# A change to a kernel

A Trainium2 kernel in Tile. Each change is traced through the code before it is run; then its result is given, and at the end why.

## The inputs

From the reference program:

~~~python
D_MODEL = 1024
BATCH = 1
SEQ = 512
DEPTH = 2
SB_HEADS = 4
SB_HEAD_DIM = 128
SB_WIDTH = SB_HEADS * SB_HEAD_DIM
SB_BLOCK = 128
SSM_D_INNER = 3 * D_MODEL // 2
SSM_HEAD_DIM = 64
SSM_HEADS = SSM_D_INNER // SSM_HEAD_DIM
SSM_GROUPS = 8
SSM_STATE = 128
SSM_CONV = 4
SSM_CHUNK = 128
SSM_CONV_DIM = SSM_D_INNER + 2 * SSM_GROUPS * SSM_STATE
FFN_HIDDEN = 2816
NORM_EPS = 1e-6
DT_MIN = 1e-3
DT_MAX = 1e-1
IN_WIDTH = 3 * SB_WIDTH + SSM_D_INNER + SSM_CONV_DIM + SSM_HEADS + 2 * D_MODEL
IN_SPLITS = (
    SB_WIDTH,
    2 * SB_WIDTH,
    3 * SB_WIDTH,
    3 * SB_WIDTH + SSM_D_INNER,
    3 * SB_WIDTH + SSM_D_INNER + SSM_CONV_DIM,
    3 * SB_WIDTH + SSM_D_INNER + SSM_CONV_DIM + SSM_HEADS,
    3 * SB_WIDTH + SSM_D_INNER + SSM_CONV_DIM + SSM_HEADS + D_MODEL,
)
kernel_name = "hybrid_stickbreaking_mamba2_macaron"
_drawn_inputs = setup_inputs
def setup_inputs(seed: int = 0) -> dict:
    key = jax.random.key(seed)
    ks = jax.random.split(key, 24)
    def dense(k, shape, fan_in):
        return jax.random.normal(k, shape, jnp.float32) * (fan_in ** -0.5)
    def gain(k, width):
        return 1.0 + 0.02 * jax.random.normal(k, (DEPTH, width), jnp.float32)
    dt = jnp.exp(jax.random.uniform(ks[8], (DEPTH, SSM_HEADS), jnp.float32,
                                    minval=math.log(DT_MIN), maxval=math.log(DT_MAX)))
    dt_bias = dt + jnp.log(-jnp.expm1(-dt))
    a_log = jnp.log(jax.random.uniform(ks[9], (DEPTH, SSM_HEADS), jnp.float32, minval=1.0, maxval=16.0))
    return {
        "x": jax.random.normal(ks[0], (BATCH, SEQ, D_MODEL), jnp.float32),
        "ffn1_norm": gain(ks[1], D_MODEL),
        "ffn1_w_up": dense(ks[2], (DEPTH, D_MODEL, 2 * FFN_HIDDEN), D_MODEL),
        "ffn1_w_down": dense(ks[3], (DEPTH, FFN_HIDDEN, D_MODEL), FFN_HIDDEN),
        "mix_norm": gain(ks[4], D_MODEL),
        "w_in": dense(ks[5], (DEPTH, D_MODEL, IN_WIDTH), D_MODEL),
        "conv_w": dense(ks[6], (DEPTH, SSM_CONV, SSM_CONV_DIM), SSM_CONV),
        "conv_b": 0.02 * jax.random.normal(ks[7], (DEPTH, SSM_CONV_DIM), jnp.float32),
        "dt_bias": dt_bias,
        "a_log": a_log,
        "d_skip": 1.0 + 0.02 * jax.random.normal(ks[10], (DEPTH, SSM_HEADS), jnp.float32),
        "ssm_norm": gain(ks[11], SSM_D_INNER),
        "w_branch_sb": dense(ks[12], (DEPTH, SB_WIDTH, D_MODEL), SB_WIDTH),
        "w_branch_ssm": dense(ks[13], (DEPTH, SSM_D_INNER, D_MODEL), SSM_D_INNER),
        "w_out": dense(ks[14], (DEPTH, D_MODEL, D_MODEL), D_MODEL),
        "ffn2_norm": gain(ks[15], D_MODEL),
        "ffn2_w_up": dense(ks[16], (DEPTH, D_MODEL, 2 * FFN_HIDDEN), D_MODEL),
        "ffn2_w_down": dense(ks[17], (DEPTH, FFN_HIDDEN, D_MODEL), FFN_HIDDEN),
        "final_norm": 1.0 + 0.02 * jax.random.normal(ks[18], (D_MODEL,), jnp.float32),
    }
def setup_inputs(seed=0):
    import zlib
    import numpy as np
    out = dict(_drawn_inputs(seed))
    spreads = {}
    factors = {'ffn1_norm': 4.034,
     'conv_b': 2.958,
     'd_skip': 7.104,
     'ssm_norm': 4.299,
     'ffn2_norm': 5.583,
     'final_norm': 2.906}
    for name, (base, spread) in spreads.items():
        noise = np.random.default_rng([zlib.crc32(name.encode()), seed]).standard_normal(out[name].shape)
        drawn = base * np.exp(spread * noise) if base else spread * noise
        out[name] = __import__('jax').numpy.asarray(drawn.astype(out[name].dtype))
    for name, factor in factors.items():
        out[name] = (out[name] * factor).astype(out[name].dtype)
    return out
~~~

## The kernel

This version passes the check below. Parts that the changes do not touch are left out, as marked.

~~~python
from contextlib import ExitStack
import concourse.bass as bass
import concourse.tile as tile
from concourse import mybir
from concourse.masks import make_identity
F32 = mybir.dt.float32
F32R = mybir.dt.float32r
I32 = mybir.dt.int32
AF = mybir.ActivationFunctionType
ALU = mybir.AluOpType
PSUM = bass.MemoryType.PSUM
DRAM = bass.MemoryType.DRAM
ENGINES = {mybir.EngineType.PE, mybir.EngineType.Activation, mybir.EngineType.DVE, mybir.EngineType.Pool}
P = 128
SEQ = 512
NT = SEQ // P
DM = 1024
KB = DM // P
DEPTH = 2
SBH = 4
SBW = SBH * P
DIN = 1536
GROUPS = 8
HPG = 3
HD = 64
GW = HPG * HD
HEADS = GROUPS * HPG
FFN = 2816
FB = FFN // P
SLICES = ((0, 8), (8, 16), (16, 22))
EPS = 1e-6
KCONV = 4
OFF_Q, OFF_K, OFF_V = 0, SBW, 2 * SBW
OFF_Z = 3 * SBW
OFF_X = OFF_Z + DIN
OFF_B = OFF_X + DIN
OFF_C = OFF_B + GROUPS * P
OFF_DT = OFF_C + GROUPS * P
OFF_GS = OFF_DT + HEADS
OFF_GM = OFF_GS + DM
G_FFN1, G_MIX, G_FFN2, G_FIN = 0, 8, 16, 24
G_SSM = 32
G_DTB = 44
G_ALOG = G_DTB + 1
G_D = G_ALOG + 1
NPAR = G_D + HEADS
GROUP_ORDER = (3, 4, 0, 1, 2)
EARLY = 6
GATE_AT = {1: "gs", 3: "gm"}
MERGE_ORDER = tuple(range(EARLY, KB)) + tuple(range(EARLY))
NCONV = GROUPS * 4 * (KCONV + 1)
def group_cols(g):
    x0, z0 = OFF_X + g * GW, OFF_Z + g * GW
    b0, c0 = OFF_B + g * P, OFF_C + g * P
    return (list(range(x0, x0 + GW)) + list(range(z0, z0 + GW))
            + list(range(b0, b0 + P)) + list(range(c0, c0 + P)))
def ssm_rows():
    rows = []
    for p in range(GROUPS // 2):
        a, b = 2 * p * GW, (2 * p + 1) * GW
        rows += list(range(a, a + P)) + list(range(b, b + P))
        rows += list(range(a + P, a + GW)) + list(range(b + P, b + GW))
    return rows
def qkv_order():
    yield from (("q", 0), ("k", 0), ("q", 1), ("k", 1), ("v", 0), ("v", 1))
    for h in range(2, SBH):
        yield from (("q", h), ("k", h), ("v", h))
        if h == SBH - 2:
            yield "dt", None
def unit_order(layer):
    def ffn(f):
        for s, (j0, j1) in enumerate(SLICES):
            for j in range(j0, j1):
                yield (layer, f, "gate", j), KB
                yield (layer, f, "up", j), KB
            for m in range(KB):
                yield (layer, f, "down", s, m), j1 - j0
# ... lines 78 to 80 left out
    for g in range(GROUPS):
        for i, c in enumerate(GROUP_ORDER):
            yield (layer, "grp", g, c), KB
            if g < EARLY and i in GATE_AT:
                yield (layer, GATE_AT[i], g), KB
    for m in range(EARLY, KB):
        yield (layer, "gs", m), KB
        yield (layer, "gm", m), KB
    for m in MERGE_ORDER[:2]:
        yield (layer, "bsb", m), SBH
    for i, m in enumerate(MERGE_ORDER):
        yield (layer, "bssm", m, 0), 6
        yield (layer, "bssm", m, 1), 6
# ... lines 94 to 98 left out
def all_units():
    table, off = {}, 0
    for layer in range(DEPTH):
        for key, n in unit_order(layer):
            table[key] = (off, n)
            off += n * P * P
    return table, off
class Builder:
    LOOK = 2
    AHEAD = 4
    PITCH = 5
    ROOM = 3
    SPARE = 2
    def __init__(self, ctx, tc, xT, wflat, par, taps, out):
        self.tc, self.nc = tc, tc.nc
        self.ctx = ctx
        self.xT, self.wflat, self.par, self.taps, self.out = xT, wflat, par, taps, out
        self.units, _ = all_units()
        self.keys = list(self.units)
        self.pos = 0
        self.raw, self.loaded = [], []
        self.count = 0
        self.side = []
        self.xd = None
    def name(self, s):
        self.count += 1
        return f"{s}_{self.count}"
    def t(self, pool, shape, tag, dtype=F32, bufs=None):
        return pool.tile(list(shape), dtype, tag=tag, name=self.name(tag), bufs=bufs)
    def spawn(self, gen, wait=0):
        self.side.append([gen, wait])
    def tick(self):
        for task in list(self.side):
            task[1] -= 1
            if task[1] <= 0:
                try:
                    task[1] = next(task[0])
                except StopIteration:
                    self.side.remove(task)
    def flush(self):
        while self.side:
            self.tick()
    def take(self, tag):
        while not self.room[tag]:
            yield 1
        self.room[tag] -= 1
        return self.t(self.mp, [P, SEQ], tag, bufs=self.ROOM)
    def give(self, *tags):
        for tag in tags:
            self.room[tag] += 1
    def fetch(self, i):
        off, n = self.units[self.keys[i]]
        raw = self.t(self.wraw, [P, KB * P], "wraw")
        self.nc.sync.dma_start(raw[:, :n * P], self.wflat[off:off + n * P * P].rearrange("(p f) -> p f", p=P))
        self.raw.append(raw)
    def convert(self, i):
        nc = self.nc
        key = self.keys[i]
        n = self.units[key][1] * P
        raw, self.raw[i] = self.raw[i], None
        hi = self.t(self.wsp, [P, KB * P], "whi", F32R)
        lo = self.t(self.wsp, [P, KB * P], "wlo", F32R)
        nc.scalar.copy(hi[:, :n], raw[:, :n])
        yield 2
        nc.vector.tensor_tensor(lo[:, :n], raw[:, :n], hi[:, :n].bitcast(F32), op=ALU.subtract)
        self.loaded[i] = (hi, lo)
    def ahead(self):
        last = len(self.keys) - 1
        while len(self.loaded) <= min(self.pos + self.LOOK, last):
            i = len(self.loaded)
            while len(self.raw) <= i:
                self.fetch(len(self.raw))
            self.loaded.append(None)
            self.spawn(self.convert(i))
        while len(self.raw) <= min(self.pos + self.AHEAD, last) and len(self.raw) - len(self.loaded) < 2:
            self.fetch(len(self.raw))
    def unit(self, *key):
        assert self.keys[self.pos] == key, (self.keys[self.pos], key)
        self.ahead()
        w = self.loaded[self.pos]
        assert w is not None, key
        self.loaded[self.pos] = None
        self.pos += 1
        return w
    def mm3(self, ps, a, b, start, stop, **kw):
        mm = self.nc.tensor.matmul
        mm(ps, a[0], b[0], start=start, stop=False, **kw)
        mm(ps, a[1], b[0], start=False, stop=False, **kw)
        mm(ps, a[0], b[1], start=False, stop=stop, **kw)
    def dense(self, ps, w, rhs, k0, k1, start=True, stop=True, each=None):
        for k in range(k0, k1):
            ks = slice((k - k0) * P, (k - k0 + 1) * P)
            self.mm3(ps, (w[0][:, ks], w[1][:, ks]), rhs[k], start and k == k0, stop and k == k1 - 1)
            if each is not None:
                next(each, None)
            self.tick()
    def product(self, rhs, *key):
        ps = self.t(self.pmm, [P, SEQ], "mm")
        self.dense(ps, self.unit(*key), rhs, 0, self.units[key][1])
        return ps
    def project(self, *key, swap=False, aside=False):
        ps = self.t(self.pa, [P, SEQ], "pa") if aside else self.t(self.pmm, [P, SEQ], "mm")
        w, normed = self.unit(*key), self.normed
        if swap and not normed and self.scaled_blocks >= KB // 2:
            new = []
            each = self.swapped(new)
            for _ in range(len(self.hx)):
                next(each)
            self.dense(ps, w, self.h, 0, KB, each=each)
            self.h, self.normed = new, True
        else:
            self.dense(ps, w, self.h, 0, KB)
        return ps, normed
    def swapped(self, new):
        nc = self.nc
        for k in range(KB):
            hi, lo = self.hx[k] if k < len(self.hx) else self.pair(self.hp, ("hhi", "hlo"))
            new.append((hi, lo))
            nc.scalar.copy(hi, self.tt[k])
            nc.vector.tensor_tensor(lo, self.tt[k], hi.bitcast(F32), op=ALU.subtract)
            yield
    def scale_blocks(self, gain):
        while self.rs is None:
            yield 1
        for k in range(KB):
            self.nc.vector.scalar_tensor_tensor(self.tt[k], self.x[k], gain[:, k:k + 1], self.rs,
                                                op0=ALU.mult, op1=ALU.mult)
            self.scaled_blocks = k + 1
            yield 1
    def open_norm(self, tiles, gain):
        self.tt, self.normed, self.scaled_blocks = tiles, False, 0
        self.spawn(self.scale_blocks(gain))
    def split(self, parts, src, scale=None):
        hi, lo = parts
        if scale is None:
            self.nc.scalar.copy(hi, src)
        else:
            self.nc.scalar.activation(hi, src, AF.Copy, scale=scale)
        yield 1
        if scale is None:
            self.nc.vector.tensor_tensor(lo, src, hi.bitcast(F32), op=ALU.subtract)
        else:
            self.nc.vector.scalar_tensor_tensor(lo, src, scale, hi.bitcast(F32), op0=ALU.mult, op1=ALU.subtract)
    def pair(self, pool, tags, shape=(P, SEQ)):
        return tuple(self.t(pool, shape, tag, F32R) for tag in tags)
    def opening_loads(self):
        nc, n = self.nc, KB * P // 2
        self.raw = [self.t(self.wraw, [P, KB * P], "wraw") for _ in range(2)]
        for half in range(2):
            hs = slice(half * n, half * n + n)
            for i, raw in enumerate(self.raw):
                off, _ = self.units[self.keys[i]]
                src = self.wflat[off:off + KB * P * P].rearrange("(p f) -> p f", p=P)
                nc.scalar.dma_start(raw[:, hs], src[:, hs])
        for m in range(KB):
            nc.sync.dma_start(self.x[m], self.xT[m])
    def opening(self, gain):
        nc, n = self.nc, 2 * P
        raws, w = self.raw, []
        self.raw, self.loaded = [None, None], [None, None]
        for _ in raws:
            w.append((self.t(self.wsp, [P, KB * P], "whi", F32R), self.t(self.wsp, [P, KB * P], "wlo", F32R)))
        ps = [self.t(self.pmm, [P, SEQ], "mm") for _ in raws]
        for k in range(KB):
            for i, (raw, (hi, lo)) in enumerate(zip(raws, w)):
                if k % 2 == 0:
                    cs = slice(k * P, k * P + n)
                    nc.scalar.copy(hi[:, cs], raw[:, cs])
                    nc.vector.tensor_tensor(lo[:, cs], raw[:, cs], hi[:, cs].bitcast(F32), op=ALU.subtract)
                if i == 0:
                    for _ in self.norm_split(k, gain):
                        pass
            ks, h = slice(k * P, k * P + P), self.h[k]
            for a, b in ((0, 0), (1, 0), (0, 1)):
                for p, parts in zip(ps, w):
                    nc.tensor.matmul(p, parts[a][:, ks], h[b], start=k + a + b == 0, stop=k == KB - 1 and b == 1)
            if k >= KB - 3 and k % 2:
                self.pos = k // 2 - 2
                self.ahead()
            self.tick()
            self.tick()
        self.pos = 2
        return ps
    def consts(self):
        nc = self.nc
        c = self.cst
        self.ident = c.tile([P, P], F32, name="ident")
        make_identity(nc, self.ident)
        self.ones = c.tile([P, P], F32, name="ones")
        nc.vector.memset(self.ones, 1.0)
        self.eps = c.tile([P, 1], F32, name="eps")
        nc.vector.memset(self.eps, EPS)
        self.nones = c.tile([P, P], F32R, name="nones")
        self.ntri = c.tile([P, P], F32R, name="ntri")
        with self.tc.tile_pool(name="cst_tmp", bufs=1, reuse_waits="tile") as tp:
            neg = tp.tile([P, P], F32, name="neg")
            nc.vector.memset(neg, -1.0)
            nc.vector.tensor_copy(self.nones, neg)
            tri = tp.tile([P, P], F32, name="tri")
            nc.gpsimd.affine_select(out=tri, in_=neg, pattern=[[-1, P]], compare_op=ALU.is_ge, fill=0.0,
                                    base=0, channel_multiplier=1)
            nc.vector.tensor_copy(self.ntri, tri)
    def rsqrt_small(self, v, y):
        eng = self.nc.vector
        t = self.t(self.mp, v.shape, "gnt", bufs=1)
        eng.tensor_scalar(y.bitcast(I32), v.bitcast(I32), -0.5, 1597463007.0, op0=ALU.mult, op1=ALU.add)
        for _ in range(3):
            eng.scalar_tensor_tensor(t, y, -0.5, v, op0=ALU.mult, op1=ALU.mult)
            eng.tensor_tensor(t, t, y, op=ALU.mult)
            eng.scalar_tensor_tensor(y, t, 1.5, y, op0=ALU.add, op1=ALU.mult)
    def norm_start(self):
        self.h = []
        self.rs = None
    def norm_split(self, m, gain):
        nc, x = self.nc, self.x[m]
        hi, lo = self.pair(self.hp, ("hhi", "hlo"))
        nc.scalar.activation(hi, x, AF.Copy, scale=gain[:, m:m + 1])
        yield 1
        nc.vector.scalar_tensor_tensor(lo, x, gain[:, m:m + 1], hi.bitcast(F32), op0=ALU.mult, op1=ALU.subtract)
        self.h.append((hi, lo))
    def norm_square(self, m, last=False):
        nc, x = self.nc, self.x[m]
        if m == 0:
            self.acc = self.t(self.nrm, [P, SEQ], "acc")
            nc.scalar.activation(self.acc, x, AF.Square)
            return
        sq = self.t(self.nrm, [P, SEQ], "sq")
        nc.scalar.activation(sq, x, AF.Square)
        self.parts = [self.acc]
        if last and m == KB - 1:
            self.parts.append(sq)
            return
        yield 1
        eng = nc.gpsimd if self.pos > 2 and m < KB - 1 else nc.vector
        eng.tensor_tensor(self.acc, self.acc, sq, op=ALU.add)
    def norm_end(self, wait):
        nc = self.nc
        yield wait
        ps = self.t(self.ptr, [P, SEQ], "pt")
        for part in self.parts:
            nc.tensor.matmul(ps, self.ones, part, start=part is self.parts[0], stop=part is self.parts[-1])
        yield 3
        y, t = self.t(self.nrm, [P, SEQ], "rs"), self.t(self.nrm, [P, SEQ], "acc")
        v = self.t(self.nrm, [P, SEQ], "sq")
        nc.scalar.activation(y, ps, AF.Ln, scale=1.0 / DM, bias=self.eps)
        nc.scalar.activation(y, y, AF.Exp, scale=-0.5)
        nc.vector.tensor_scalar(v, ps, 1.0 / DM, EPS, op0=ALU.mult, op1=ALU.add)
        yield 2
        nc.vector.tensor_tensor(t, y, v, op=ALU.mult)
        nc.vector.scalar_tensor_tensor(t, t, -0.5, y, op0=ALU.mult, op1=ALU.mult)
        nc.vector.scalar_tensor_tensor(y, t, 1.5, y, op0=ALU.add, op1=ALU.mult)
        self.rs = y
    def scaled(self, r, ps, scale=None):
        nc = self.nc
        while self.rs is None:
            yield 1
        if scale is None:
            nc.vector.tensor_tensor(r, ps, self.rs, op=ALU.mult)
        else:
            nc.vector.scalar_tensor_tensor(r, ps, scale, self.rs, op0=ALU.mult, op1=ALU.mult)
    def gate(self, pg, g, normed):
        nc = self.nc
        if normed:
            nc.scalar.activation(g, pg, AF.Silu)
        else:
            yield from self.scaled(g, pg)
            yield 3
            nc.scalar.activation(g, g, AF.Silu)
            yield 1
            nc.gpsimd.tensor_tensor(g, g, self.rs, op=ALU.mult)
        self.gated[g.name] = True
        yield 1
    def up(self, pu, g, fp, ap, act):
        while not self.gated.pop(g.name, False):
            yield 1
        a = self.t(fp, [P, SEQ], "a")
        self.nc.vector.tensor_tensor(a, pu, g, op=ALU.mult)
        yield 1
        parts = self.pair(ap, ("act", "act"))
        yield from self.split(parts, a)
        act.append(parts)
    def down(self, pd, m, gain, last):
        x = self.x[m]
        self.nc.vector.scalar_tensor_tensor(x, pd, 0.5, x, op0=ALU.mult, op1=ALU.add)
        if last:
            yield from self.x_final(m, gain)
    def x_final(self, m, gain):
        x = self.x[m]
        yield 1
        if gain is not None:
            yield from self.norm_split(m, gain)
        else:
            self.xg.append(self.t(self.fin, [P, SEQ], "xg", bufs=KB))
        if m == 0:
            self.nc.scalar.preload_act_table_set("natural_log_exp_and_others")
        yield from self.norm_square(m, gain is None)
        if gain is None:
            self.nc.scalar.activation(self.xg[m], x, AF.Copy, scale=self.pars[0][:, G_FIN + m:G_FIN + m + 1])
        if self.xd is not None:
            self.nc.sync.dma_start(self.xd[m], x)
        if m == KB - 1:
            yield from self.norm_end(3)
    def ffn(self, layer, f, gain, gain_next):
        tc = self.tc
        with tc.tile_pool(name=f"act{layer}{f}", bufs=18, reuse_waits="tile") as ap, \
                tc.tile_pool(name=f"ffn{layer}{f}", bufs=3, reuse_waits="tile") as fp, \
                tc.tile_pool(name=f"hx{layer}{f}", bufs=self.SPARE, reuse_waits="tile") as hx, \
                tc.tile_pool(name=f"tt{layer}{f}", bufs=KB, reuse_waits="tile") as tp:
            self.hx = [self.pair(hx, ("xhi", "xlo")) for _ in range(self.SPARE)]
            self.gated = {}
            self.open_norm([self.t(tp, [P, SEQ], "tt") for _ in range(KB)], gain)
            for s, (j0, j1) in enumerate(SLICES):
                act = []
                last = s == len(SLICES) - 1
                for j in range(j0, j1):
                    g = self.t(fp, [P, SEQ], "g")
                    if self.pos == 0:
                        (pg, pu), normed = self.opening(gain), False
                        self.spawn(self.gate(pg, g, normed))
                    else:
                        pg, normed = self.project(layer, f, "gate", j)
                        self.spawn(self.gate(pg, g, normed))
                        pu, _ = self.project(layer, f, "up", j, swap=True)
                    self.spawn(self.up(pu, g, fp, ap, act))
                for m in range(KB):
                    ps = self.t(self.pmm, [P, SEQ], "mm")
                    self.dense(ps, self.unit(layer, f, "down", s, m), act, 0, j1 - j0)
                    if last and m == 0:
                        self.norm_start()
                        self.xd = self.t(self.dr, [KB, P, SEQ], "xd") if f == 1 else None
                    self.spawn(self.down(ps, m, gain_next, last))
    def dt_stage(self, layer, ps):
        nc, mp = self.nc, self.mp
        par = self.pars[layer]
        b = [slice(32 * i, 32 * i + 32) for i in range(4)]
        x = yield from self.take("raw")
        nc.vector.tensor_scalar(x, ps, par[:, G_DTB:G_DTB + 1], None, op0=ALU.add)
        restart = self.t(mp, [P, NT, P], "y", bufs=1)
        nc.gpsimd.memset(restart, 1.0)
        nc.gpsimd.memset(restart[:, :, 0:1], 0.0)
        yield 2
        u = yield from self.take("raw")
        nc.scalar.activation(u, x, AF.Abs)
        nc.scalar.activation(u, u, AF.Exp, scale=-1.0)
# ... lines 443 to 485 left out
        nc.vector.tensor_copy(self.tok, pt)
        self.give("raw", "raw", "cv", "cv")
        self.dt_done = True
    def transposed(self, src, n=NT):
        pt = self.t(self.ptr, [P, SEQ], "pt")
        for c in range(n):
            cs = slice(c * P, (c + 1) * P)
            self.nc.tensor.transpose(pt[:, cs], src[:, cs], self.ident)
        return pt[:, :n * P].rearrange("p (c d) -> p c d", d=P)
    def qkv_parts(self, t, ps, normed, parts):
        scale = P ** -0.5 if t == "q" else None
        if normed and t != "v":
            two = self.pair(self.yt, ("yt", "yt"))
            yield from self.split(two, ps, scale)
            parts[t] = two
            return
        r = yield from self.take("raw")
        if normed:
            self.nc.scalar.copy(r, ps)
# ... lines 505 to 513 left out
        yield from self.split(two, r)
        self.give("raw")
        parts[t] = two
    def causal(self, ap, op):
        self.nc.gpsimd.affine_select(out=ap, in_=ap, pattern=[[1, P]], compare_op=op, fill=0.0,
                                     base=0, channel_multiplier=-1)
    def attention(self, h, parts):
        nc, mp = self.nc, self.mp
        while self.attention_on or "k" not in parts:
            yield 1
        self.attention_on = True
        yield 1
        q, k = parts["q"], parts["k"]
        at = [sum(SEQ - i * P for i in range(j)) for j in range(NT + 1)]
        spt = [self.t(mp, [P, at[NT]], "xz", F32R) for _ in range(2)]
        pzs, sps, ws, bufs, ready = {}, {}, {}, {}, set()
        def scores(j):
            n = SEQ - j * P
            js, qs = slice(j * P, (j + 1) * P), slice(j * P, SEQ)
            while not self.scratch_free:
                yield 1
            slot = bufs[j] = self.scratch_free.pop(0)
            e = self.scratch[:, slot, :n]
            pz = pzs[j] = self.t(self.pa, [P, SEQ], "pa")
            self.mm3(pz[:, :n], (k[0][:, js], k[1][:, js]), (q[0][:, qs], q[1][:, qs]), True, True)
            yield 1 if n < 300 else 2
            nc.scalar.activation(e, pz[:, :n], AF.Abs)
            nc.scalar.activation(e, e, AF.Exp, scale=-1.0)
            nc.scalar.activation(e, e, AF.Ln, bias=1.0)
            yield 2 if n < 300 else 3
            nc.vector.scalar_tensor_tensor(e, pz[:, :n], 0.0, e, op0=ALU.max, op1=ALU.add)
            yield 1
            self.causal(e[:, :P], ALU.is_gt)
            yield 1
            yield from self.split([s[:, at[j]:at[j] + n] for s in spt], e)
            yield 2
            sps[j] = [s[:, at[j]:at[j] + n] for s in spt]
        def weights(j):
            n = SEQ - j * P
            while j not in sps:
                yield 1
            pz = pzs[j]
            for i in reversed(range(j, NT)):
                lhs = self.ntri if i == j else self.nones
                for part in sps[i]:
                    nc.tensor.matmul(pz[:, (i - j) * P:n], lhs, part, start=False,
                                     stop=(i == j and part is sps[i][1]), skip_group_check=True)
            yield 1 if n < 300 else 2
            w = self.scratch[:, bufs[j], :n]
            nc.scalar.activation(w, pz[:, :n], AF.Exp)
            yield 1
            self.causal(w[:, :P], ALU.is_gt)
            yield 1
            two = self.pair(mp, [("bT", "cT", "btok", "dec")[j]] * 2, (P, n))
            yield from self.split(two, w)
            self.scratch_free.append(bufs[j])
            ws[j] = two
        self.spawn(scores(3))
        yield 1
        self.spawn(scores(2))
        self.spawn(weights(3))
        self.spawn(weights(2))
        while 3 not in ws:
            yield 1
        self.spawn(scores(1))
        self.spawn(weights(1))
        while 2 not in ws:
            yield 1
        self.spawn(scores(0))
        self.spawn(weights(0))
        while 0 not in sps:
            yield 1
        yield 1
        self.attention_on = False
        while len(ws) < NT or "v" not in parts:
            yield 1
        yield 2
        v = parts["v"]
        po = self.t(self.ptr, [P, SEQ], "pt")
        for j in range(NT):
            self.mm3(po[:, j * P:], (v[0][:, j, :], v[1][:, j, :]), ws[j], j == 0, j == NT - 1,
                     skip_group_check=True)
        yield 2
        two = self.pair(self.yo, ("ohi", "olo"))
        yield from self.split(two, po)
        self.y_sb.append(two)
    def conv_block(self, g, c, ps, proj):
        nc, mp = self.nc, self.mp
        r = yield from self.take("raw")
        u = yield from self.take("cv")
        early = len(self.y_sb) < SBH or not self.dt_done
        src, scale = u, 1.0
        if c == 2:
            if early:
                nc.vector.tensor_copy(u, ps)
            else:
                src = ps
            scale = 0.5
            yield 1
        else:
            k0 = (g * 4 + (0, 1, None, 2, 3)[c]) * (KCONV + 1)
            tap = [self.conv[:, k0 + i:k0 + i + 1] for i in range(KCONV + 1)]
            nc.scalar.activation(u, ps, AF.Identity, scale=tap[KCONV - 1], bias=tap[KCONV])
            yield 2
            for i in range(1, KCONV):
                nc.vector.scalar_tensor_tensor(u[:, i:], ps[:, :SEQ - i], tap[KCONV - 1 - i], u[:, i:],
                                               op0=ALU.mult, op1=ALU.add)
                yield 1
            yield 1
        while len(self.y_sb) < SBH or not self.dt_done:
            yield 1
        nc.scalar.activation(r, src, AF.Tanh, scale=scale)
        yield 1
        if self.cumb is None:
            self.load_cum(0)
        if "xz" not in proj:
            proj["xz"] = self.t(mp, [P, NT, 2 * GW], "xz")
            proj["bT"] = self.t(mp, [P, SEQ], "bT")
            proj["cT"] = self.t(mp, [P, SEQ], "cT")
            proj["btok"] = self.t(mp, [P, NT - 1, P], "btok")
        dst = proj["bT"] if c == 3 else proj["cT"] if c == 4 else u
        nc.vector.scalar_tensor_tensor(dst, r, 1.0, src, op0=ALU.add, op1=ALU.mult)
        yield 2
        if c < 3:
            pt = self.transposed(dst)
            yield 1
            nc.scalar.activation(proj["xz"][:, :, c * P:(c + 1) * P], pt, AF.Copy, scale=0.5 if c == 2 else 1.0)
            yield 1
        elif c == 3:
            pt = self.transposed(dst, NT - 1)
            yield 1
            nc.scalar.copy(proj["btok"], pt)
        self.give("raw", "cv")
        proj["done"].add(c)
    def load_cum(self, g):
        self.cumb = self.t(self.mp, [P, HPG, SEQ], "cumb", bufs=1)
        self.nc.sync.dma_start(self.cumb, self.cum_d[g * HPG:(g + 1) * HPG, :].partition_broadcast(P))
    def ssd_group(self, layer, g, proj):
        nc, mp, tok = self.nc, self.mp, None
        par = self.pars[layer]
        h0 = g * HPG
        while self.ssd_on or not {0, 1, 3, 4} <= proj["done"]:
            yield 1
        tok = self.tok
        self.ssd_on = True
        xz, bt, ct, btok = (proj[k] for k in ("xz", "bT", "cT", "btok"))
        cumb = self.cumb
# ... lines 661 to 664 left out
        def heads(ap):
            return ap.rearrange("p (h d) -> p h d", d=HD)
        def wide(ap):
            return ap.unsqueeze(2).to_broadcast([P, HPG, HD])
        def col(band, c):
            return tok[:, c, 32 * band + h0:32 * band + h0 + HPG]
        def span(c):
            return slice(c * P, (c + 1) * P)
        def prepare(c):
            dec = decs[c] = self.t(mp, [P, HPG, P], "dec")
            x = heads(xz[:, c, :GW])
            if c < NT - 1:
                xws[c] = self.t(mp, [P, HPG, HD], "xw")
                nc.gpsimd.tensor_tensor(xws[c], x, wide(col(3, c)), op=ALU.mult)
            xdts[c] = self.t(mp, [P, HPG, HD], "xdt")
            nc.gpsimd.tensor_tensor(xdts[c], x, wide(col(0, c)), op=ALU.mult)
            for i in range(HPG):
                nc.scalar.activation(dec[:, i, :], cumb[:, i, span(c)], AF.Relu, scale=-1.0,
# ... lines 683 to 704 left out
        def outer(c):
# ... lines 706 to 720 left out
            while 2 not in proj["done"]:
                yield 1
            nc.gpsimd.tensor_tensor(yc, yc, xz[:, c, GW:], op=ALU.mult)
            yield 2
            sq = self.t(mp, [P, GW], "t1")
            nc.scalar.activation(sq, yc, AF.Square, accum_out=ss[:, c:c + 1])
            finished.append(c)
        self.spawn(prepare(0))
# ... lines 729 to 731 left out
        for c in range(NT):
# ... lines 733 to 736 left out
            if c + 2 < NT:
                self.spawn(prepare(c + 2), 1)
            elif c + 2 == NT and g < GROUPS - 1:
                yield 1
                self.load_cum(g + 1)
# ... lines 742 to 750 left out
        tail = self.tail
        yn = yield from self.take("raw")
        yn = yn.rearrange("p (c d) -> p c d", d=P)
        side = slice(HD * (g % 2), HD * (g % 2) + HD)
        nc.vector.tensor_tensor(yn, y[:, :, :P], rstd.unsqueeze(2).to_broadcast([P, NT, P]), op=ALU.mult)
        for c in range(NT):
            nc.scalar.activation(tail[:, c, side], y[:, c, P:], AF.Copy, scale=rstd[:, c:c + 1])
        self.ssd_on = False
        todo = [(yn, 3 * (g // 2) + g % 2)]
        if g % 2:
            todo.append((tail, 3 * (g // 2) + 2))
        for src, blk in todo:
            yield 3
            pt = self.transposed(src.rearrange("p c d -> p (c d)")).rearrange("p c d -> p (c d)")
            if src is yn:
                self.give("raw")
            yield 1
            gain = par[:, G_SSM + blk:G_SSM + blk + 1]
            hi, lo = self.pair(self.yt, ("yt", "yt"))
            nc.scalar.activation(hi, pt, AF.Copy, scale=gain)
            yield 1
            nc.vector.scalar_tensor_tensor(lo, pt, gain, hi.bitcast(F32), op0=ALU.mult, op1=ALU.subtract)
            self.y_ssm[blk] = (hi, lo)
        self.groups_left -= 1
    def sigma(self, ps, r, spill=None):
        yield 1
        self.nc.scalar.activation(r, ps, AF.Tanh, scale=0.5)
        if spill is None:
            self.gated[r.name] = True
        else:
            yield 2
            self.nc.sync.dma_start(spill, r)
    def gated_part(self, ps, r):
        while r.name not in self.gated:
            yield 1
        self.nc.vector.scalar_tensor_tensor(r, r, 1.0, ps, op0=ALU.add, op1=ALU.mult)
    def merge(self, ps, gs, gm, mg):
        yield from self.gated_part(ps, gm)
        self.nc.vector.tensor_tensor(gs, gs, gm, op=ALU.add)
        yield 1
        two = self.pair(mg, ("mhi", "mlo"))
        yield from self.split(two, gs)
        self.merged.append(two)
    def mix_out(self, ps, m, gain):
        x = self.x[m]
        self.nc.vector.scalar_tensor_tensor(x, ps, 0.5, x, op0=ALU.mult, op1=ALU.add)
        yield from self.x_final(m, gain)
    def mixer(self, layer):
# ... lines 799 to 805 left out
        for i in range(4):
            while i == 3 and self.scaled_blocks < KB // 2:
                self.tick()
            first.append(self.project(layer, *order[i], swap=i == 3, aside=i < 2))
        xd, self.xd = self.xd, None
        self.xpool.__exit__(None, None, None)
        with ExitStack() as mix:
            enter = mix.enter_context
            self.yo = enter(tc.tile_pool(name=f"yo{layer}", bufs=SBH, reuse_waits="tile"))
            self.yt = enter(tc.tile_pool(name=f"yt{layer}", bufs=24, reuse_waits="tile"))
            gp = enter(tc.tile_pool(name=f"gates{layer}", bufs=2, reuse_waits="tile"))
            gates, self.gated = {}, {}
            self.gd = self.t(self.dr, [2 * EARLY, P, SEQ], "gd")
            def open_gate(t, m):
                ps, _ = self.project(layer, t, m)
                r = self.t(gp, [P, SEQ], t)
                self.spawn(self.sigma(ps, r, self.gd[2 * m + (t == "gm")] if m < EARLY else None))
                return r
            def branch_sb(m):
                self.spawn(self.gated_part(self.product(self.y_sb, layer, "bsb", m), gates[m][0]))
            with tc.tile_pool(name=f"mp{layer}", bufs=2, reuse_waits="tile") as self.mp:
                self.attention_on, self.ssd_on, self.dt_done = False, False, False
                self.groups_left, self.cumb = GROUPS, None
                self.room = {"raw": self.ROOM, "cv": self.ROOM}
                self.scratch, self.scratch_free = self.t(self.mp, [P, HPG, SEQ], "cumb", bufs=1), list(range(HPG))
                parts = [{} for _ in range(SBH)]
                for i, (t, h) in enumerate(order):
                    if t == "dt":
                        self.spawn(self.dt_stage(layer, self.project(layer, "dt")[0]))
# ... lines 835 to 855 left out
            with tc.tile_pool(name=f"mg{layer}", bufs=KB, reuse_waits="tile") as mg, \
                    tc.tile_pool(name=f"gr{layer}", bufs=2, reuse_waits="tile") as gr:
                self.merged = []
                def refill(i):
                    m = MERGE_ORDER[i]
                    gates[m] = [self.t((gp, gr)[i // 2 % 2], [P, SEQ], t) for t in ("gs", "gm")]
                    for r, src in zip(gates[m], self.gd[2 * m:2 * m + 2]):
                        nc.sync.dma_start(r, src)
                        self.gated[r.name] = True
                def merge(i, ps):
                    yield from self.merge(ps, *gates.pop(MERGE_ORDER[i]), mg)
                    if i + 4 < KB:
                        refill(i + 4)
                refill(2)
                refill(3)
                for i, m in enumerate(MERGE_ORDER):
                    ps = self.t(self.pmm, [P, SEQ], "mm")
                    self.dense(ps, self.unit(layer, "bssm", m, 0), self.y_ssm, 0, 6, stop=False)
                    self.dense(ps, self.unit(layer, "bssm", m, 1), self.y_ssm, 6, 12, start=False)
                    self.spawn(merge(i, ps))
                    if i + 2 < KB:
                        branch_sb(MERGE_ORDER[i + 2])
                gain = self.pars[layer][:, G_FFN2:G_FFN2 + KB]
                for m in range(KB):
                    nc.sync.dma_start(self.x[m], xd[m])
                    ps = self.t(self.pmm, [P, SEQ], "mm")
                    self.dense(ps, self.unit(layer, "out", m), self.merged, 0, KB)
                    if m == 0:
                        self.norm_start()
                    self.spawn(self.mix_out(ps, m, gain))
    def open_x(self):
        self.xpool = self.tc.tile_pool(name=self.name("xpool"), bufs=KB, side="right", reuse_waits="tile")
        xp = self.xpool.__enter__()
        self.x = [self.t(xp, [P, SEQ], "x") for _ in range(KB)]
    def build(self):
        nc, tc, enter = self.nc, self.tc, self.ctx.enter_context
        self.cst = enter(tc.tile_pool(name="cst", bufs=1))
        self.nrm = enter(tc.tile_pool(name="nrm", bufs=1))
        self.hp = enter(tc.tile_pool(name="hp", bufs=KB))
        self.wraw = enter(tc.tile_pool(name="wraw", bufs=3))
        self.wsp = enter(tc.tile_pool(name="wsp", bufs=3))
        self.dr = enter(tc.tile_pool(name="dr", bufs=2, space=DRAM))
        self.pmm = enter(tc.tile_pool(name="pmm", bufs=4, space=PSUM))
        self.pa = enter(tc.tile_pool(name="pa", bufs=2, space=PSUM))
        self.ptr = enter(tc.tile_pool(name="ptr", bufs=2, space=PSUM))
        self.open_x()
        nc.scalar.preload_act_table_set("natural_log_exp_and_others")
        self.pars = [self.cst.tile([P, NPAR], F32, name=f"par{layer}") for layer in range(DEPTH)]
        nc.scalar.dma_start(self.pars[0], self.par[0])
        self.opening_loads()
        nc.scalar.dma_start(self.pars[1], self.par[1])
        self.consts()
        warm = self.t(self.ptr, [P, SEQ], "pt")
        for _ in range(8):
            nc.tensor.matmul(warm[:, :P], self.ones, self.ones, start=True, stop=True)
        self.norm_start()
        for m in range(KB):
            self.spawn(self.norm_square(m), 12 + m)
        self.spawn(self.norm_end(22))
        for layer in range(DEPTH):
            par = self.pars[layer]
            self.ffn(layer, 1, par[:, G_FFN1:G_FFN1 + KB], par[:, G_MIX:G_MIX + KB])
            self.mixer(layer)
            if layer < DEPTH - 1:
                self.ffn(layer, 2, par[:, G_FFN2:G_FFN2 + KB], self.pars[layer + 1][:, G_FFN1:G_FFN1 + KB])
        with tc.tile_pool(name="fin", bufs=KB, reuse_waits="tile") as self.fin:
            self.xg = []
            self.ffn(DEPTH - 1, 2, self.pars[DEPTH - 1][:, G_FFN2:G_FFN2 + KB], None)
            self.flush()
            for m in range(KB):
                nc.vector.tensor_tensor(self.xg[m], self.xg[m], self.rs, op=ALU.mult)
                nc.sync.dma_start(self.out[m], self.xg[m])
        self.xpool.__exit__(None, None, None)
def decoder(tc, xT, wflat, par, taps, out):
    with ExitStack() as ctx:
        with tc.manual_schedule(engines=ENGINES):
            Builder(ctx, tc, xT, wflat, par, taps, out).build()
def lay_out(inputs):
    import numpy as np
# ... lines 935 to 938 left out
    for layer in range(DEPTH):
# ... lines 940 to 944 left out
        for key, n in unit_order(layer):
            kind = key[1] if key[1] not in (1, 2) else key[2]
            if kind in ("gate", "up"):
                w = a[f"ffn{key[1]}_w_up"][layer]
# ... lines 949 to 999 left out
    xT = np.ascontiguousarray(a["x"][0].T).reshape(KB, P, SEQ)
    return {"xT": xT, "wflat": flat, "par": par, "taps": taps}
def kernel(**inputs):
# ... lines 1003 to 1009 left out
    for name, a in lay_out(inputs).items():
        a = _np.ascontiguousarray(a)
        arrays[f"in_{name}_dram"] = a
        args.append(nc.dram_tensor(f"in_{name}_dram", a.shape, _mybir.dt.from_np(a.dtype), kind="ExternalInput").ap())
    out = nc.dram_tensor("out_0_dram", (KB, P, SEQ), _mybir.dt.float32, kind="ExternalOutput").ap()
# ... lines 1015 to 1020 left out
~~~

## The check

Each version is built for the chip and then run in the instruction-level simulator with its race detector on. The run must end, and the outputs must be finite and agree with the reference within bounds. A version can fail by a data race, a semaphore race, a deadlock, NaN or inf, wrong values, a read of memory that it has not written, or a refusal by the build. The simulator fills memory that was never written with NaN and refuses most reads of bytes that still belong to an earlier tile. Tile gives a tile its slot at its first write; tiles of one tag take their slots in the order in which the code first writes them, while other ready work may be reordered; a deadlock over slots is found when the kernel is built.

## Change 1, to the kernel above

~~~diff
--- before.py
+++ after.py
@@ -120,11 +120,16 @@
         self.count = 0
         self.side = []
         self.xd = None
+        self.logs = True
     def name(self, s):
         self.count += 1
         return f"{s}_{self.count}"
     def t(self, pool, shape, tag, dtype=F32, bufs=None):
         return pool.tile(list(shape), dtype, tag=tag, name=self.name(tag), bufs=bufs)
+    def tables(self, logs):
+        if logs and not self.logs:
+            self.nc.scalar.preload_act_table_set("natural_log_exp_and_others")
+        self.logs = logs
     def spawn(self, gen, wait=0):
         self.side.append([gen, wait])
     def tick(self):
@@ -242,15 +247,18 @@
     def pair(self, pool, tags, shape=(P, SEQ)):
         return tuple(self.t(pool, shape, tag, F32R) for tag in tags)
     def opening_loads(self):
-        nc, n = self.nc, KB * P // 2
+        nc, n = self.nc, 2 * P
         self.raw = [self.t(self.wraw, [P, KB * P], "wraw") for _ in range(2)]
-        for half in range(2):
-            hs = slice(half * n, half * n + n)
-            for i, raw in enumerate(self.raw):
-                off, _ = self.units[self.keys[i]]
-                src = self.wflat[off:off + KB * P * P].rearrange("(p f) -> p f", p=P)
-                nc.scalar.dma_start(raw[:, hs], src[:, hs])
-        for m in range(KB):
+        def weights(i, cs):
+            off, _ = self.units[self.keys[i]]
+            src = self.wflat[off:off + KB * P * P].rearrange("(p f) -> p f", p=P)
+            nc.sync.dma_start(self.raw[i][:, cs], src[:, cs])
+        for i in range(2):
+            weights(i, slice(0, n))
+            nc.sync.dma_start(self.x[i], self.xT[i])
+        for i in range(2):
+            weights(i, slice(n, KB * P))
+        for m in range(2, KB):
             nc.sync.dma_start(self.x[m], self.xT[m])
     def opening(self, gain):
         nc, n = self.nc, 2 * P
@@ -258,7 +266,7 @@
         self.raw, self.loaded = [None, None], [None, None]
         for _ in raws:
             w.append((self.t(self.wsp, [P, KB * P], "whi", F32R), self.t(self.wsp, [P, KB * P], "wlo", F32R)))
-        ps = [self.t(self.pmm, [P, SEQ], "mm") for _ in raws]
+        ps = [self.t(self.pa, [P, SEQ], "pa") for _ in raws]
         for k in range(KB):
             for i, (raw, (hi, lo)) in enumerate(zip(raws, w)):
                 if k % 2 == 0:
@@ -272,11 +280,11 @@
             for a, b in ((0, 0), (1, 0), (0, 1)):
                 for p, parts in zip(ps, w):
                     nc.tensor.matmul(p, parts[a][:, ks], h[b], start=k + a + b == 0, stop=k == KB - 1 and b == 1)
-            if k >= KB - 3 and k % 2:
-                self.pos = k // 2 - 2
+            if k == KB - 1:
                 self.ahead()
             self.tick()
             self.tick()
+        self.tick()
         self.pos = 2
         return ps
     def consts(self):
@@ -322,14 +330,14 @@
             self.acc = self.t(self.nrm, [P, SEQ], "acc")
             nc.scalar.activation(self.acc, x, AF.Square)
             return
-        sq = self.t(self.nrm, [P, SEQ], "sq")
+        sq = self.tt[m] if self.pos <= 8 else self.t(self.nrm, [P, SEQ], "sq")
         nc.scalar.activation(sq, x, AF.Square)
         self.parts = [self.acc]
         if last and m == KB - 1:
             self.parts.append(sq)
             return
         yield 1
-        eng = nc.gpsimd if self.pos > 2 and m < KB - 1 else nc.vector
+        eng = nc.gpsimd if self.pos > 8 and m < KB - 1 else nc.vector
         eng.tensor_tensor(self.acc, self.acc, sq, op=ALU.add)
     def norm_end(self, wait):
         nc = self.nc
@@ -359,10 +367,12 @@
     def gate(self, pg, g, normed):
         nc = self.nc
         if normed:
+            self.tables(False)
             nc.scalar.activation(g, pg, AF.Silu)
         else:
             yield from self.scaled(g, pg)
             yield 3
+            self.tables(False)
             nc.scalar.activation(g, g, AF.Silu)
             yield 1
             nc.gpsimd.tensor_tensor(g, g, self.rs, op=ALU.mult)
@@ -390,7 +400,7 @@
         else:
             self.xg.append(self.t(self.fin, [P, SEQ], "xg", bufs=KB))
         if m == 0:
-            self.nc.scalar.preload_act_table_set("natural_log_exp_and_others")
+            self.tables(True)
         yield from self.norm_square(m, gain is None)
         if gain is None:
             self.nc.scalar.activation(self.xg[m], x, AF.Copy, scale=self.pars[0][:, G_FIN + m:G_FIN + m + 1])
@@ -537,6 +547,7 @@
             pz = pzs[j] = self.t(self.pa, [P, SEQ], "pa")
             self.mm3(pz[:, :n], (k[0][:, js], k[1][:, js]), (q[0][:, qs], q[1][:, qs]), True, True)
             yield 1 if n < 300 else 2
+            self.tables(True)
             nc.scalar.activation(e, pz[:, :n], AF.Abs)
             nc.scalar.activation(e, e, AF.Exp, scale=-1.0)
             nc.scalar.activation(e, e, AF.Ln, bias=1.0)
@@ -622,6 +633,7 @@
             yield 1
         while len(self.y_sb) < SBH or not self.dt_done:
             yield 1
+        self.tables(False)
         nc.scalar.activation(r, src, AF.Tanh, scale=scale)
         yield 1
         if self.cumb is None:
@@ -774,6 +786,7 @@
         self.groups_left -= 1
     def sigma(self, ps, r, spill=None):
         yield 1
+        self.tables(False)
         self.nc.scalar.activation(r, ps, AF.Tanh, scale=0.5)
         if spill is None:
             self.gated[r.name] = True
@@ -910,8 +923,8 @@
             nc.tensor.matmul(warm[:, :P], self.ones, self.ones, start=True, stop=True)
         self.norm_start()
         for m in range(KB):
-            self.spawn(self.norm_square(m), 12 + m)
-        self.spawn(self.norm_end(22))
+            self.spawn(self.norm_square(m), 16 + m)
+        self.spawn(self.norm_end(25))
         for layer in range(DEPTH):
             par = self.pars[layer]
             self.ffn(layer, 1, par[:, G_FFN1:G_FFN1 + KB], par[:, G_MIX:G_MIX + KB])
~~~

### Trace

1. The diff, hunk by hunk.
 - `__init__`, `tables`: a Python flag `logs`; one ACT table preload when it turns from False to True.
 - `opening_loads`: the first two `wraw` tiles and `x[0..7]` are all loaded from the sync queue, in column pieces 0:256 and 256:1024.
 - `opening`: the two accumulators move from tag `mm` (4 banks) to `pa` (2 banks); `ahead` runs once, at k=7 with `pos`=0; one extra tick.
 - `norm_square`: for `pos <= 8` the square goes to `self.tt[m]`, and the add is on VectorE.
 - `gate`, `x_final`, `scores`, `conv_block`, `sigma`: calls to `tables`.
 - `build`: waits 16+m and `norm_end(25)`.

2. Loads. For i=0 and 1, `weights(i, slice(0, n))` with n=256 writes columns 0:256, and then x[i] is written. The second loop writes 256:1024. Together they cover all 1024 columns with no overlap. `opening` reads `raw[:, cs]` at k=0 (0:256), k=2 (256:512), k=4 and k=6 (768:1024). Units 0 and 1 are gate and up with n=KB, so `src` is [128, 1024] and the shapes match. x[2..7] follow, so all eight x tiles are written. Queue order on sync does not order landing, as the Trainium skill says of DMAs, but each reader gets its own wait from Tile. No later sync DMA is needed by an earlier one. Every byte read has a writer.

3. Tick arithmetic. `tick` subtracts first, then runs at <= 0. The opening makes 2 ticks for each of 8 k values, and then one more: ticks 1 to 17. `norm_square(0)` runs at tick 16, m=1 at tick 17, m=7 at tick 23; the add of m=7 comes at tick 24. `norm_end(25)` was spawned with wait 0, so its first `next` comes at tick 1 and yields 25; its matmul is issued at tick 26. Could the matmul be emitted before the last add, summing seven blocks? No: 24 precedes 26, and `self.parts` is `[self.acc]` because `last` is False. The old waits gave 20 against 23.

4. Is `convert(2)` finished when `unit` asks for it? At k=7 `ahead` sees `loaded` of length 2 and min(0+2) = 2, so i=2: `fetch(2)`, then the spawn. The later loop fetches 3 and 4 (differences 0 and 1, length 5 stops at limit 4). `convert(2)` first runs at tick 15, yields 2, and finishes at tick 17, which is the added `self.tick()`. Then `pos = 2`, and `unit(.., "gate", 1)` finds `loaded[2]` set. Without the added tick the assertion would fire; with it, the line `self.loaded[i] = (hi, lo)` has run.

5. Next unit. With `pos`=2, `ahead` spawns converts 3 and 4 and fetches 5 and 6. Both converts start at tick 18 and end at tick 20; the up projection of j=1 calls `unit` after tick 25. Loaded in time.

6. Slots of `wraw` (3). Raw 0, 1, 2 take three; raw 3 and 4 need raw 0 and 1, whose last conversion is at k=6, before the fetch. Raw 5 needs raw 2 (reads emitted at ticks 15 and 17). Raw 6 is requested before `convert(3)` is emitted, at tick 18. Could this be a cycle? `convert(3)` needs only raw 3, which precedes raw 6 on the sync queue, and raw 3 waits only for raw 0. Nothing that ACT or DVE must do first waits for raw 6. The order resolves.

7. Slots of `whi`/`wlo` (3). Units 0, 1, 2 fill them. Unit 3 waits for unit 0, whose last matmul is emitted at k=7; that matmul waits for `h[7]`, produced earlier on ACT and DVE. Unit 4 waits for unit 1 likewise. No forward wait in either in-order queue.

8. PSUM. Tag `pa` has 2 slots of [128, 512] F32, one 2 KiB bank each; the opening takes both. The two open accumulation groups are interleaved, but in different banks, so one start cannot clear the other's bits, in line with the Trainium skill's PSUM page. The start is at k=a=b=0 and the stop at k=7, b=1. They are released by `scaled(g, pg)` and by `up`. Who else takes `pa` meanwhile? Printed users are `project(aside=True)` in the mixer and `scores`, both long after. `mm` now has four free slots for gate/up 1 and gate/up 2.

9. Can the fifth `mm` tile block? After tick 26 `norm_end` yields 3 (tick 29), then 2, and sets `rs` at tick 31. Gates 0 and 1 both issue `scaled` at tick 31, Silu at 34, the GpSimd multiply at 35. Gate 3 starts only after up 2, near tick 50. The releases for gate 1 and up 1 are therefore emitted before the fifth allocation. The g tiles (3 slots) are first written in order 0, 1, 2.

10. `tt[m]` as scratch. Does `self.tt` exist at tick 17? `open_norm` runs before `opening`, so yes. ACT writes `tt[m]`; DVE adds it to `acc`; later `scale_blocks` overwrites `tt[k]` on DVE after `rs` is set (ticks 31 to 38). The overwrite follows the add in emitted order and depends on `rs`, which depends on `acc`; Tile adds the waits. First-write order is 1..7 and then 0, but there are 8 slots for 8 tiles, so order cannot starve any. Type and shape, F32 [128, 512], match those of `sq`. At ticks 17 to 24 `pos` is 0 to 3, so all opening blocks take this branch; later norms have `pos` far above 8.

11. The `sq` tag is first written in `norm_end` by `v`, from PSUM on DVE: legal, and its one slot is free. `t` takes the `acc` slot after the ones-matmul has read the old tile.

12. Swapping. Up 1 begins after tick 25, when `scaled_blocks` is 0, so it uses `self.h`. Up 2 begins after tick 41, with all eight blocks scaled at tick 38. `swapped` therefore reads complete `tt` tiles, not squares.

13. Tables. `tables(True)` preloads only after a Silu or Tanh cleared the flag. Can a skipped preload leave Exp or Ln with the wrong set? The Trainium skill says a compiler pass puts a load before every activation that needs one; the preload touches no SBUF or PSUM. At `x_final` with m=0, preceding gates or sigmas have set the flag False, so the load remains. `scores` adds one preload on ACT before Abs, with the same set name as at `build`. Activations in the left-out lines of `dt_stage` and `prepare` cannot be judged in detail; their loads rest on the same pass.

14. Other left-out lines (`mixer`, `project` callers, `unit_order`) are untouched by the change except through `tables`, so nothing decisive hides there. SBUF use does not grow.

15. Weighing: the suspicions on slots, tick counts, scratch reuse and banks all closed. The riskiest new access is the square into `tt[m]` that `scale_blocks` later overwrites, closed by `while self.rs is None`, with the last add at tick 24 and `rs` at tick 31. Next is `loaded[2]`, closed by the added tick. The forecast is a pass.

Verdict before the run: it passes the check (chance of passing: 88 in 100).

### Result

The version passed the check.

## Why change 1 passed

A near version deadlocked:

~~~text
DeadlockException: Deadlock detected!
Tile mm_74_373 (needed by I-376, InstMatmult from kernel.py::190) is waiting for a slot of tag 'mm' of pool 'pmm' (bufs=4); all of that tag's slots are held by mm_30_172, mm_31_173, mm_56_285, mm_69_341.
Tile wraw_94_477 (needed by I-478, InstDMACopy from kernel.py::157) is waiting for a slot of tag 'wraw' of pool 'wraw' (bufs=3); all of that tag's slots are held by wraw_70_342, wraw_75_374, wraw_83_420.
If the tiles on a line above must be live at the same time, raise bufs= for their tag or give some of them another tag.
  line 1028, in kernel: with _tile.TileContext(nc) as tc:
~~~

From that version to this one:

~~~diff
--- before.py
+++ after.py
@@ -267,5 +267,5 @@
         for _ in raws:
             w.append((self.t(self.wsp, [P, KB * P], "whi", F32R), self.t(self.wsp, [P, KB * P], "wlo", F32R)))
-        ps = [self.t(self.pmm, [P, SEQ], "mm") for _ in raws]
+        ps = [self.t(self.pa, [P, SEQ], "pa") for _ in raws]
         for k in range(KB):
             for i, (raw, (hi, lo)) in enumerate(zip(raws, w)):
@@ -331,5 +331,5 @@
             nc.scalar.activation(self.acc, x, AF.Square)
             return
-        sq = self.t(self.nrm, [P, SEQ], "sq")
+        sq = self.tt[m] if self.pos <= 8 else self.t(self.nrm, [P, SEQ], "sq")
         nc.scalar.activation(sq, x, AF.Square)
         self.parts = [self.acc]
@@ -925,5 +925,5 @@
         for m in range(KB):
             self.spawn(self.norm_square(m), 16 + m)
-        self.spawn(self.norm_end(34))
+        self.spawn(self.norm_end(25))
         for layer in range(DEPTH):
             par = self.pars[layer]
~~~

The easiest place to break was the `mm` tag: four slots. The opening pair is freed only by work that needs `self.rs`, and `self.rs` needs the ones-matmul of `norm_end` on TensorE.

Near version: the opening used `mm`, so with gate 1 and up 1 all four slots were taken (likely mm_30, mm_31, mm_56, mm_69). Opening ticks are 1 to 17, gate 1 is 18 to 25 and up 1 is 26 to 33. Gate 2, the fifth tile (likely mm_74), starts its matmuls before tick 34. With `norm_end(34)` the ones-matmul is emitted at tick 35, behind gate 2 on the PE queue, which `manual_schedule` apparently keeps in emission order. Gate 2 waits for a slot, the slot for `rs`, and `rs` for a matmul behind gate 2. The `wraw` line is likely the back-up behind that stall.

This version: `self.t(self.pa, [P, SEQ], "pa")` makes gate 3, at tick 50, the fifth `mm` tile, and `norm_end(25)` emits the ones-matmul at tick 26, with `rs` at 31. By the counts, either line alone breaks this cycle (not run). The square moving to `self.tt[m]` is not named by the message.

The deciding rule, slots plus in-order queues, comes from the code and the message.

On a chip. No chip run of this version is shown, and a pass in the simulator leaves that open.

The trace in hindsight. The forecast was right. Step 9 decided it, with step 8: the fifth `mm` tile comes near tick 50, while `scaled` is emitted at tick 31 and the reads that free the first `mm` pair end at tick 35. Step 3 supplied the ones-matmul at tick 26. The trace did not spell out that this matmul must precede a blocked gate matmul on PE, which is the ordering the near version got wrong. Steps 3, 8 and 9 hold, but step 13 overstates when it says that `scores` adds one preload: it adds a call to `tables(True)`, which emits a preload only when `self.logs` is False. The pass settles the doubt over `loaded[2]` at tick 17, and the doubt over the square in `tt[m]` in the simulator only. Step 13 rested in part on left-out activations; the pass shows no fault there.

To carry over. When accumulators wait for a late statistic that is itself computed on TensorE, and `manual_schedule` keeps the PE queue in emission order, count the ticks: the statistic's matmul must be emitted before the first matmul that needs a slot those accumulators hold.
